# Widening the late-token share of the second gate half from 64 to 80 tokens, with eight-way packing and five scatter blocks

A Trainium2 kernel in raw Bass, reviewed for correctness before it was run.

## The reference

~~~python
import jax, jax.numpy as jnp
from jax import lax
import numpy as np
D_MODEL = 1024
BATCH = 1
SEQ = 256
DEPTH = 2
N_MIXERS = 2
N_CONV_LAYERS = (DEPTH + 1) // 2
N_POOL_LAYERS = DEPTH // 2
CONV_WIDTH = 3
POOL_WINDOWS = (2, 4, 8, 16)
N_POOL_GROUPS = len(POOL_WINDOWS)
POOL_GROUP_W = D_MODEL // N_POOL_GROUPS
N_KEYS = 128
N_EXPERTS = N_KEYS * N_KEYS
PEER_HEADS = 8
PEER_TOPK = 16
D_QUERY = 256
D_HALF = D_QUERY // 2
TOK_CHUNK = 128
N_MOD = 6
EPS = 1e-6
kernel_name = "hybrid_shortconv_pool_peer_adaln"
def rmsnorm(x, g):
    xf = x.astype(jnp.float32)
    y = xf * lax.rsqrt(jnp.mean(xf * xf, axis=-1, keepdims=True) + EPS)
    return (y * g.astype(jnp.float32)).astype(x.dtype)
def modulate(h, shift, scale):
    return h * (1.0 + scale[:, None, :]) + shift[:, None, :]
def short_conv_mixer(h, w_in, conv_w, w_out):
    S = h.shape[1]
    proj = h @ w_in
    b_gate, c_gate, u = jnp.split(proj, 3, axis=-1)
    v = c_gate * u
    vp = jnp.pad(v, ((0, 0), (CONV_WIDTH - 1, 0), (0, 0)))
    conv = conv_w[0] * vp[:, 0:S]
    for k in range(1, CONV_WIDTH):
        conv = conv + conv_w[k] * vp[:, k:k + S]
    return (b_gate * conv) @ w_out
def pool_mixer(h, w_in, w_grp, scale, w_out):
    B, S, D = h.shape
    u = (h @ w_in).reshape(B, S, N_POOL_GROUPS, POOL_GROUP_W)
    cs = jnp.cumsum(u.astype(jnp.float32), axis=1)
    t = jnp.arange(S)
    pooled = []
    for g, w in enumerate(POOL_WINDOWS):
        cg = cs[:, :, g]
        lag = jnp.pad(cg, ((0, 0), (w, 0), (0, 0)))[:, :S]
        cnt = jnp.minimum(t + 1, w).astype(jnp.float32)[None, :, None]
        pooled.append((cg - lag) / cnt)
    pooled = jnp.stack(pooled, axis=2).astype(u.dtype) - u
    z = jnp.einsum('bsgi,gio->bsgo', pooled, w_grp).reshape(B, S, D) * scale
    return z @ w_out
def peer_ffn(h, w_q, k1, k2, u_tab, v_tab):
    B, S, D = h.shape
    T = B * S
    ht = h.reshape(T, D)
    q = (ht @ w_q).reshape(T, PEER_HEADS, 2, D_HALF)
    s1 = jnp.einsum('thd,nd->thn', q[:, :, 0], k1)
    s2 = jnp.einsum('thd,nd->thn', q[:, :, 1], k2)
    v1, i1 = lax.top_k(s1, PEER_TOPK)
    v2, i2 = lax.top_k(s2, PEER_TOPK)
    cand = (v1[..., :, None] + v2[..., None, :]).reshape(T, PEER_HEADS, PEER_TOPK * PEER_TOPK)
    sc, flat = lax.top_k(cand, PEER_TOPK)
    e1 = jnp.take_along_axis(i1, flat // PEER_TOPK, axis=-1)
    e2 = jnp.take_along_axis(i2, flat % PEER_TOPK, axis=-1)
    idx = e1 * N_KEYS + e2
    gate = jax.nn.softmax(sc.astype(jnp.float32), axis=-1).astype(h.dtype)
    n_chunks = T // TOK_CHUNK
    def block(args):
        xc, ic, gc = args
        ug = u_tab[ic]
        act = jax.nn.gelu(jnp.einsum('td,thkd->thk', xc, ug), approximate=False)
        vg = v_tab[ic]
        return jnp.einsum('thk,thkd->td', gc * act, vg)
    out = lax.map(block, (ht.reshape(n_chunks, TOK_CHUNK, D),
                          idx.reshape(n_chunks, TOK_CHUNK, PEER_HEADS, PEER_TOPK),
                          gate.reshape(n_chunks, TOK_CHUNK, PEER_HEADS, PEER_TOPK)))
    return out.reshape(B, S, D)
def setup_inputs(seed: int = 0) -> dict:
    key = jax.random.key(seed)
    ks = jax.random.split(key, 20)
    D = D_MODEL
    nrm = lambda k, shape, s: jax.random.normal(k, shape, jnp.float32) * s
    inv = D ** -0.5
    return {
        "x": nrm(ks[0], (BATCH, SEQ, D), 1.0),
        "c": nrm(ks[1], (BATCH, D), 1.0),
        "norm1_g": 1.0 + nrm(ks[2], (DEPTH, D), 0.05),
        "norm2_g": 1.0 + nrm(ks[3], (DEPTH, D), 0.05),
        "w_mod": nrm(ks[4], (DEPTH, D, N_MOD * D), 0.5 * inv),
        "b_mod": nrm(ks[5], (DEPTH, N_MOD * D), 0.02),
        "conv_w_in": nrm(ks[6], (N_CONV_LAYERS, D, 3 * D), inv),
        "conv_w": nrm(ks[7], (N_CONV_LAYERS, CONV_WIDTH, D), CONV_WIDTH ** -0.5),
        "conv_w_out": nrm(ks[8], (N_CONV_LAYERS, D, D), inv),
        "pool_w_in": nrm(ks[9], (N_POOL_LAYERS, D, D), inv),
        "pool_w_grp": nrm(ks[10], (N_POOL_LAYERS, N_POOL_GROUPS, POOL_GROUP_W, POOL_GROUP_W), POOL_GROUP_W ** -0.5),
        "pool_scale": 1.0 + nrm(ks[11], (N_POOL_LAYERS, D), 0.1),
        "pool_w_out": nrm(ks[12], (N_POOL_LAYERS, D, D), inv),
        "peer_w_q": nrm(ks[13], (DEPTH, D, PEER_HEADS * D_QUERY), inv),
        "peer_k1": nrm(ks[14], (DEPTH, N_KEYS, D_HALF), D_HALF ** -0.5),
        "peer_k2": nrm(ks[15], (DEPTH, N_KEYS, D_HALF), D_HALF ** -0.5),
        "peer_u": nrm(ks[16], (DEPTH, N_EXPERTS, D), inv),
        "peer_v": nrm(ks[17], (DEPTH, N_EXPERTS, D), 0.5),
        "final_g": 1.0 + nrm(ks[18], (D,), 0.05),
    }
def reference(x, c, norm1_g, norm2_g, w_mod, b_mod, conv_w_in, conv_w, conv_w_out,
              pool_w_in, pool_w_grp, pool_scale, pool_w_out,
              peer_w_q, peer_k1, peer_k2, peer_u, peer_v, final_g):
    c_act = jax.nn.silu(c)
    for i in range(DEPTH):
        mod = c_act @ w_mod[i] + b_mod[i]
        sh1, sc1, g1, sh2, sc2, g2 = jnp.split(mod, N_MOD, axis=-1)
        h = modulate(rmsnorm(x, norm1_g[i]), sh1, sc1)
        j = i // N_MIXERS
        if i % N_MIXERS == 0:
            y = short_conv_mixer(h, conv_w_in[j], conv_w[j], conv_w_out[j])
        else:
            y = pool_mixer(h, pool_w_in[j], pool_w_grp[j], pool_scale[j], pool_w_out[j])
        x = x + g1[:, None, :] * y
        h = modulate(rmsnorm(x, norm2_g[i]), sh2, sc2)
        x = x + g2[:, None, :] * peer_ffn(h, peer_w_q[i], peer_k1[i], peer_k2[i], peer_u[i], peer_v[i])
    return rmsnorm(x, final_g)
_drawn_inputs = setup_inputs
def setup_inputs(seed=0):
    import zlib
    import numpy as np
    out = dict(_drawn_inputs(seed))
    spreads = {}
    factors = {}
    for name, (base, spread) in spreads.items():
        noise = np.random.default_rng([zlib.crc32(name.encode()), seed]).standard_normal(out[name].shape)
        drawn = base * np.exp(spread * noise) if base else spread * noise
        out[name] = __import__('jax').numpy.asarray(drawn.astype(out[name].dtype))
    for name, factor in factors.items():
        out[name] = (out[name] * factor).astype(out[name].dtype)
    return out
~~~

## The kernel before

This version passed the check below.

Parts that the change does not touch are left out, as marked.

~~~python
from contextlib import ExitStack
import concourse.bass as bass
from concourse import mybir
F32 = mybir.dt.float32
F32R = mybir.dt.float32r
BF16 = mybir.dt.bfloat16
U32 = mybir.dt.uint32
ALU = mybir.AluOpType
ACT = mybir.ActivationFunctionType
AX_X = mybir.AxisListType.X
P = 128
D = 1024
DC = D // P
T = 256
TC = T // P
LAYERS = 2
NEXT = 5
MODS = 6
HEADS = 8
KEYS = 128
TOPK = 16
HALF = KEYS // 2
EPS = 1e-6
RING = 4
AHEAD = 3
WINDOWS = (16, 8, 4, 2)
PAD = max(WINDOWS)
TAPS = 3
SET = 8
SETS = P // SET
PAIRS = SET // 2
LATE_T = 64
LATE_UP = 108
LATE_SETS = LATE_T // SET
LAYER_SETS = 2 * SETS - LATE_SETS
WAYS = 4
LATE_S = LATE_T * WAYS // P
LATE_K = TOPK // WAYS
LATE_GROUPS = HALF // 2
TURN = 76
FIRST_SET = 80
BANKS = 4
FOLDS = BANKS + KEYS - FIRST_SET
PARTS = 3
CHUNK = 1024
CHUNKS = KEYS * P // CHUNK
WRING = 4
WTILES = 2
GROUPS = KEYS // WTILES
LOWEST = -3.0e38
C_C, C_N1, C_N2 = 0, 8, 24
C_BM = 40
C_CW = C_BM + LAYERS * MODS * DC
C_PS = C_CW + TAPS * DC
C_FG = C_PS + DC
C_IOTA = C_FG + DC
C_EYE = C_IOTA + P
C_CNT = C_EYE + P
SMALL = C_CNT + len(WINDOWS) * PAD
HEAD = [(1, 0, 1), (1, 1, 1), (1, 2, 2), (1, 4, 2), (1, 6, 2), (0, 0, 2), (0, 2, 2), (0, 4, 2), (0, 6, 1), (0, 7, 1)]
STREAM = [[("conv_in", 24), ("conv_out", 8), ("query", 16), ("up", KEYS), ("down", KEYS)],
          [("pool_in", 8), ("pool_group", 4), ("pool_out", 8), ("query", 16), ("up", KEYS), ("down", KEYS)]]
def places():
    at, n = {}, 0
    for layer, runs in enumerate(STREAM):
        for name, tiles in runs:
            at[layer, name] = n
            n += tiles
    return at, n
class Steps:
    def __init__(self, eng, sem):
        self.eng, self.sem, self.n = eng, sem, 0
    def did(self, ins):
        ins.then_inc(self.sem, 1)
        self.n += 1
        return self.n
    def need(self, value):
        self.eng.wait_ge(self.sem, value)
    def link(self, ins):
        self.need(self.did(ins))
def program(nc, small, x_in, k_t, w_mod, conv_in, conv_out, query, up, down, pool_in, pool_group, pool_out,
            x_spill, out):
    AT, TILES = places()
    tiles_of = {("conv_in", 0): conv_in, ("conv_out", 0): conv_out, ("pool_in", 1): pool_in,
                ("pool_group", 1): pool_group, ("pool_out", 1): pool_out}
    for layer in range(LAYERS):
        for name, src in (("query", query), ("up", up), ("down", down)):
            tiles_of[name, layer] = src[layer]
    with ExitStack() as ctx:
        def sb(name, shape, dt):
            return ctx.enter_context(nc.sbuf_tensor(name, shape, dt))
        def sem(name):
            return ctx.enter_context(nc.semaphore(name))
        A = sb("acts", [P, KEYS * T], F32)
        raw = sb("raw", [P, RING, D], F32)
        high = [sb(f"high{s}", [P, DC, P], F32R) for s in range(RING)]
        low = [sb(f"low{s}", [P, DC, P], F32R) for s in range(RING)]
        mov = sb("mov", [P, DC, 2, T], F32R)
        mov_h, mov_l = mov[:, :, 0], mov[:, :, 1]
        sm = sb("sm", [P, SMALL], F32)
        mod = sb("mod", [P, MODS * DC], F32)
        gs = sb("gs", [P, DC], F32)
        cact = sb("cact", [P, DC], F32)
        ctmp = sb("ctmp", [P, DC], F32)
        ones = sb("ones", [P, P], F32)
        eps = sb("eps", [P, 1], F32)
        warm = sb("warm", [P, 1], F32)
        zeros = sb("zeros", [P, P], BF16)
        same32 = sb("same32", [P, P], F32)
        added = sb("added", [P, T], F32)
        GT0, DEST = added[:, 0:P], added[:, P:T].bitcast(U32)
        tok = sb("tok", [P, 1], F32)
        idx1 = sb("idx1", [P, P], BF16)
        idx2 = sb("idx2", [P, P], BF16)
        gate = sb("gate", [P, P // 2, PARTS, 2], BF16)
        wt = [added[:]] + [mov_h[:, RING + n].bitcast(F32) for n in range(WRING - 1)]
        table = [nc.dram_tensor(f"table{n}", (P * KEYS * P, 1), F32, kind="Internal").ap() for n in range(LAYERS)]
        rows = [v.rearrange("(p n) one -> p (n one)", p=P) for v in table]
        table2 = [nc.dram_tensor(f"late{n}", (P * KEYS * LATE_T, 1), F32, kind="Internal").ap() for n in range(LAYERS)]
        rows2 = [v.rearrange("(p n) one -> p (n one)", p=P) for v in table2]
        shelf = [nc.dram_tensor(f"shelf{n}", (LATE_S, P, 2 * P // WAYS), F32, kind="Internal").ap() for n in range(LAYERS)]
        wt2 = [mov_l[:, RING + n, 0:WTILES * LATE_T].bitcast(F32) for n in range(WRING)]
        hot1 = sb("hot1", [P, 2, PAIRS, PARTS, HALF, 2], BF16)
        hot2 = sb("hot2", [P, 2, PAIRS, P, 2], BF16)
        gate_rest = hot2[:].rearrange("p a b c d -> p (a b c d)").bitcast(F32)[:, 0:P]
        LN = P // WAYS
        spare = [gate[:, 0:LATE_T // 2].rearrange("p h n two -> p (h n two)").bitcast(F32)[:, 0:2 * LN],
                 idx1[:, 0:LATE_T].bitcast(F32), idx2[:, 0:LATE_T].bitcast(F32)]
        LATE_AT = [spare[0][:, 0:LN].bitcast(U32), spare[1].bitcast(U32)]
        LATE_GATE = [spare[0][:, LN:2 * LN], spare[2]]
        iota = sm[:, C_IOTA:C_IOTA + KEYS].bitcast(BF16).rearrange("p (n two) -> p n two", two=2)
        eye = sm[:, C_EYE:C_EYE + P]
        def part(a, n):
            return A[:, a:a + n]
        X = part(0, DC * T).rearrange("p (c t) -> p c t", c=DC)
        mtile = part(2048, 2 * D).rearrange("p (s n) -> p s n", s=2)
        ntile = part(10240, NEXT * D).rearrange("p (s n) -> p s n", s=NEXT)
        macc = part(4096, MODS * D).rearrange("p (m n) -> p m n", m=MODS)
        keys = part(15360, 2 * P).rearrange("p (s n) -> p s n", s=2)
        msum = part(16064, MODS * D // 32).rearrange("p (m n) -> p m n", m=MODS)
        B0 = HALF * T
        mhead = part(B0, 2 * DC * D).rearrange("p (m k n) -> p m k n", m=2, k=DC)
        xr = part(13312, DC * T).rearrange("p (c t) -> p c t", c=DC)
        SQ0 = 11264
        sq = part(SQ0, DC * T).rearrange("p (c t) -> p c t", c=DC)
        sd = part(10240, TC)
        rstd = part(10240 + TC, TC)
        total = part(10240 + 3 * T, T)
        diag = part(10240 + 2 * TC, T).rearrange("p (c t) -> p c t", c=TC)
        vp = part(B0, 2 * (T + 2)).rearrange("p (s t) -> p s t", s=2)
        cs = part(B0 + 1024, 2 * T).rearrange("p (s t) -> p s t", s=2)
        cv = part(B0 + 1536, 3 * T).rearrange("p (s t) -> p s t", s=3)
        Z = part(B0 + 2560, DC * T).rearrange("p (c t) -> p c t", c=DC)
        UP = part(B0 + 4864, DC * (PAD + T)).rearrange("p (c t) -> p c t", c=DC)
        W1 = part(B0 + 7168, 2 * (PAD + T)).rearrange("p (c t) -> p c t", c=2)
        W2 = part(B0 + 7936, 2 * (PAD + T)).rearrange("p (c t) -> p c t", c=2)
        WS = part(B0 + 8704, 2 * PAD).rearrange("p (c t) -> p c t", c=2)
        ROWS = TC * HEADS
        E = part(B0, TC * D).rearrange("p (tc n) -> p tc n", tc=TC)
        B1 = TURN * T
        Q = part(B1, 2 * HEADS * T).rearrange("p (n t) -> p n t", n=2 * HEADS)
        S = part(B1 + 4096, ROWS * 2 * KEYS)
        EQ = part(B1 + 8192, 2 * 2 * TOPK * TOPK)
        o = B1 + 9216
        SC = part(o, T)
        FL = part(o + 256, T).bitcast(U32)
        IDX = part(o + 512, 2 * T).bitcast(U32)
        LPLACE = part(o, P)
        PACK = part(o + 256, 2 * P).rearrange("p (q a n) -> p q a n", q=WAYS, a=2)
        AB = part(o + 1024, 4 * TOPK).bitcast(U32)
        EX = part(o + 1088, 2 * T)
        GT1 = part(o + 1600, P)
        PLACE = part(o + 1600 + P, TOPK)
        SUM = part(o + 1856, ROWS)
        RS = part(o + 1872, ROWS)
        twice = part(15616, KEYS).bitcast(BF16).rearrange("p (n two) -> p n two", two=2)
        nothing = hot2[:].rearrange("p a b c d -> p (a b c d)").bitcast(F32)
        own = part(15616 + KEYS, P)
        v16 = part(o + 1888, 4 * TOPK).rearrange("p (r s n) -> p r s n", r=2, s=2)
        s3 = part(o + 1952, 4 * KEYS).rearrange("p (r s n) -> p r s n", r=2, s=2)
        cand = part(o + 2464, 2 * TOPK * TOPK).rearrange("p (r n) -> p r n", r=2)
        cand2 = part(o + 2976, 2 * TOPK * TOPK).rearrange("p (r n) -> p r n", r=2)
        def psum(name, n):
            return ctx.enter_context(nc.psum_tensor(name, [P, n, 512], F32))
        ps = psum("ps", 2)
        gp = psum("gp", 2)
        acc = psum("acc", 4)
        raw_full = [sem(f"raw_full{s}") for s in range(RING)]
        high_ready = sem("high_ready")
        low_ready = sem("low_ready")
        product = sem("product")
        evac_dve = sem("evac_dve")
        evac_act = sem("evac_act")
        folded = sem("folded")
        block_left = sem("block_left")
        half_out = sem("half_out")
        small_in, x_in_s, keys_in = sem("small_in"), sem("x_in_s"), sem("keys_in")
        mhead_in = [sem(f"mhead_in{n}") for n in range(len(HEAD))]
        mtile_in = [sem(f"mtile_in{n}") for n in range(2)]
        shift2_in = [sem(f"shift2_in{n}") for n in range(2)]
        shift2_used = sem("shift2_used")
        mtile_used = sem("mtile_used")
        next_in = [sem(f"next_in{n}") for n in range(NEXT)]
        next_used = sem("next_used")
# ... lines 205 to 219 left out
        picked, landed, weighed = sem("picked"), sem("landed"), sem("weighed")
        zeroed = [sem(f"zeroed{n}") for n in range(LAYERS)]
        wt_in = [sem(f"wt_in{n}") for n in range(WRING)]
        packed, shelved, fetched = sem("packed"), sem("shelved"), sem("fetched")
        zeroed2 = [sem(f"zeroed2_{n}") for n in range(LAYERS)]
        late_in = [sem(f"late_in{n}") for n in range(LATE_S)]
        wt2_in = [sem(f"wt2_in{n}") for n in range(WRING)]
        weighed2 = sem("weighed2")
# ... lines 228 to 240 left out
        GROUP = range(AT[1, "pool_group"], AT[1, "pool_group"] + 4)
# ... lines 242 to 254 left out
        def _(sp):
# ... lines 256 to 262 left out
                    sp.wait_ge(low_ready, j + (n0 - RING + 1))
                src = tiles_of[name, layer]
                src = src[j] if static else src[bass.ds(j, 1)].rearrange("a p n -> (a p) n")
                sp.dma_start(tile_row(s), src).then_inc(raw_full[s], 16)
            def load_mod(layer, m, k, t, slot):
                sp.wait_ge(mtile_used, t + 1)
                sp.dma_start(mtile[:, slot], w_mod[layer, k * P:(k + 1) * P, m * D:(m + 1) * D]
                             ).then_inc(mtile_in[slot], 16)
            for n, (m, k, ks) in enumerate(HEAD):
                if n == 2:
                    sp.dma_start(A[:, 0:DC * T], x_in).then_inc(x_in_s, 16)
                if n == len(HEAD) - 2:
                    load(0, "conv_in", 0, 0)
                sp.dma_start(mhead[:, m, k:k + ks],
                             w_mod[0, k * P:(k + ks) * P, m * D:(m + 1) * D].rearrange("(k p) n -> p k n", p=P)
                             ).then_inc(mhead_in[n], 16)
            mods = [(m, k) for k in range(DC) for m in (2, 4)]
            behind = [3 + 3 * (u // 2) + 2 * (u % 2) for u in range(2 * DC)]
            shift2 = {10: 0, 18: 1, 24: 2, 25: 3, 27: 4, 28: 5, 30: 6, 31: 7}
            for t in range(1, 32):
                if t < 24:
                    load(0, "conv_in", t, t % RING)
                elif t < 32:
                    load(0, "conv_out", t - 24, t % RING)
                for u in range(2 * DC):
                    if behind[u] == t:
                        load_mod(0, *mods[u], u, u % 2)
                if t in shift2:
                    n = shift2[t]
                    sp.wait_ge(macc_done, 1)
                    if n >= 2:
                        sp.wait_ge(shift2_in[n % 2], (n // 2) * 16)
                    sp.dma_start(mhead[:, 1, n], w_mod[0, n * P:(n + 1) * P, 3 * D:4 * D]
                                 ).then_inc(shift2_in[n % 2], 16)
            def run(layer, name, tiles, first=0):
                with sp.Fori(0, tiles // RING) as i:
                    for s in range(RING):
                        load(layer, name, i * RING + (first + s), s)
            def clear(layer, at):
                cols = bass.ds(at, CHUNK) if not isinstance(at, int) else slice(at, at + CHUNK)
                sp.dma_start(rows[layer][:, cols], nothing).then_inc(zeroed[layer], 16)
            def clear_late(layer, n):
                at = HALF * LATE_T + n * CHUNK
                sp.dma_start(rows2[layer][:, at:at + CHUNK], nothing).then_inc(zeroed2[layer], 16)
            sp.wait_ge(const_ready, 5)
            for layer in range(LAYERS):
                if layer == 1:
                    run(1, "pool_in", 8)
                    for q in range(4):
                        sp.wait_ge(low_ready, GROUP[q] - RING + 1)
                        sp.dma_start(raw[:, q, 0:D // 2], pool_group[q][:, 0:D // 2]).then_inc(raw_full[q], 16)
                    run(1, "pool_out", 8)
                for j in range(16):
                    load(layer, "query", j, j % RING)
                    if j % 2:
                        k = j // 2
                        if layer == 0:
                            sp.wait_ge(shift2_used, k + 1)
                        else:
                            sp.wait_ge(z_ready, DC)
                        sp.dma_start(mhead[:, 1, k], w_mod[layer, k * P:(k + 1) * P, 5 * D:6 * D]
                                     ).then_inc(gate2_in[k], 16)
                    elif layer == 0:
                        clear(0, j // 2 * CHUNK)
                if layer == 0:
                    for j in range(8):
                        load(0, "up", j, j % RING)
                        clear(0, (8 + j) * CHUNK)
                    with sp.Fori(0, CHUNKS // 2) as i:
                        for s in range(RING):
                            load(0, "up", i * RING + (8 + s), s)
                            if s % 2:
                                clear(1, i * (2 * CHUNK) + s // 2 * CHUNK)
                    done = 8 + CHUNKS // 2 * RING
                    for n in range(LAYERS * LATE_T * HALF // CHUNK):
                        load(0, "up", done + n, n % RING)
                        clear_late(n % LAYERS, n // LAYERS)
                    done += LAYERS * LATE_T * HALF // CHUNK
                else:
                    done = 0
                run(layer, "up", LATE_UP - done, done)
                sp.wait_ge(shelved, 16 * LATE_S * (layer + 1))
                sp.wait_ge(hot1_ready, layer * LAYER_SETS + LATE_SETS)
                sp.dma_start(spare[0], shelf[layer][0]).then_inc(fetched, 16)
                for n in (1, 2):
                    sp.dma_start(spare[n], shelf[layer][1][:, (n - 1) * LN:n * LN]).then_inc(fetched, 16)
                run(layer, "up", KEYS - LATE_UP, LATE_UP)
                def fetch(i, s, free):
                    if free is not None:
                        sp.wait_ge(weighed, free)
                    n = WTILES * P
                    at = i * (WRING * n) + s * n
                    cols = bass.ds(at, n) if not isinstance(at, int) else slice(at, at + n)
                    sp.dma_start(wt[s], rows[layer][:, cols]).then_inc(wt_in[s], 16)
                for j in range(2 * RING):
                    load(layer, "down", j, j % RING)
                    if j == 0:
                        sp.wait_ge(landed, 16 * TOPK * HEADS * (layer + 1))
                    elif j == RING - 1:
                        sp.wait_ge(product, AT[layer, "down"] + RING)
                    for q in ({0: (0,), RING - 1: (1, 2, 3)}.get(j, ())):
                        fetch(0, q, layer * GROUPS - WRING + q + 1 if layer else None)
                with sp.Fori(0, (HALF - 2 * RING) // RING) as i:
                    for s in range(RING):
                        load(layer, "down", i * RING + (2 * RING + s), s)
                        fetch(i + 1, s, i * WRING + (layer * GROUPS + s + 1))
                for q in range(RING):
                    load(layer, "down", HALF + q, q)
                    fetch(GROUPS // WRING - 1, q, (layer + 1) * GROUPS - 2 * WRING + q + 1)
                sp.wait_ge(wl_ready, (2 * layer + 1) * HALF)
                sp.wait_ge(spilled, 16 * (layer + 1))
                sp.dma_start(A[:, 0:DC * T], x_spill).then_inc(reloaded, 16)
                if layer == 1:
                    run(1, "down", HALF - RING, HALF + RING)
                else:
                    sp.dma_start(keys, k_t[1]).then_inc(keys_in, 16)
                    for j in range(HALF):
                        if j >= RING:
                            load(0, "down", HALF + j, j % RING)
                        if j % 8 < NEXT:
                            t = j // 8 * NEXT + j % 8
                            m, k = t // DC, t % DC
                            sp.wait_ge(next_used, t + 1)
                            sp.dma_start(ntile[:, j % 8], w_mod[1, k * P:(k + 1) * P, m * D:(m + 1) * D]
                                         ).then_inc(next_in[j % 8], 16)
            for n in range(4):
                sp.wait_ge(xr_done, 4 * DC + 2 * n + 2)
                sp.dma_start(out[:, 2 * n * T:(2 * n + 2) * T],
                             A[:, B0 + 2 * n * T:B0 + (2 * n + 2) * T]).then_inc(stored, 16)
            sp.wait_ge(stored, 4 * 16)
        @block.gpsimd
        def _(pool):
            nc.gpsimd.memset(ones[:], 1.0).then_inc(const_ready, 1)
            nc.gpsimd.memset(eps[:], EPS).then_inc(const_ready, 1)
            nc.gpsimd.memset(zeros[:], 0.0).then_inc(const_ready, 1)
            nc.gpsimd.memset(macc[:, 2:MODS].rearrange("p m n -> p (m n)"), 0.0).then_inc(const_ready, 1)
            nc.gpsimd.memset(nothing, 0.0).then_inc(const_ready, 1)
            def add_gates(layer, p):
                pool.wait_ge(picked, layer * HEADS + p + 1)
                if layer or p:
                    pool.wait_ge(landed, 16 * TOPK * (layer * HEADS + p))
                for k in range(TOPK):
                    col = p * TOPK + k
                    nc.gpsimd.indirect_dma_start(
                        table[layer], bass.IndirectOffsetOnAxis(ap=DEST[:, col:col + 1], axis=0),
                        GT0[:, col:col + 1], None,
                        compute_op=ALU.add).then_inc(landed, 16)
            def add_late(layer, n, k):
                h, m = n // LATE_S, n % LATE_S
                if k == 0 and (layer or h):
                    pool.wait_ge(late_in[m], 16 * LATE_K * (layer * HEADS + h))
                col = h * LATE_K + k
                nc.gpsimd.indirect_dma_start(
                    table2[layer], bass.IndirectOffsetOnAxis(ap=LATE_AT[m][:, col:col + 1], axis=0),
                    LATE_GATE[m][:, col:col + 1], None,
                    compute_op=ALU.add).then_inc(late_in[m], 16)
            def fetch_late(layer, i, s, free):
                if free is not None:
                    pool.wait_ge(weighed2, free)
                n = WTILES * LATE_T
                at = i * (WRING * n) + (HALF * LATE_T + s * n)
                cols = bass.ds(at, n) if not isinstance(at, int) else slice(at, at + n)
                nc.gpsimd.dma_start(wt2[s], rows2[layer][:, cols]).then_inc(wt2_in[s], 16)
            for layer in range(LAYERS):
                pool.wait_ge(zeroed[layer], 16 * CHUNKS)
                for p in range(HEADS):
                    add_gates(layer, p)
                pool.wait_ge(landed, 16 * TOPK * HEADS * (layer + 1))
                pool.wait_ge(zeroed2[layer], 16 * (LATE_T * HALF // CHUNK))
                pool.wait_ge(fetched, 16 * 3 * (layer + 1))
                for n in range(LATE_S * HEADS):
                    for k in range(LATE_K):
                        add_late(layer, n, k)
                pool.wait_ge(product, AT[layer, "down"] + RING)
                for n in range(LATE_S):
                    pool.wait_ge(late_in[n], 16 * LATE_K * HEADS * (layer + 1))
                for s in range(WRING):
                    fetch_late(layer, 0, s, layer * LATE_GROUPS - WRING + s + 1 if layer else None)
                with pool.Fori(0, LATE_GROUPS // WRING - 1) as i:
                    for s in range(WRING):
                        fetch_late(layer, i + 1, s, i * WRING + (layer * LATE_GROUPS + s + 1))
        @block.scalar
        def _(act):
            act.sem_inc(evac_act, 2)
            act.sem_inc(evac_dve, 2)
            def round_tile(n, s):
                act.wait_ge(product, n + 1)
                nc.scalar.activation(taken_of(n, flat(high[s])), taken_of(n, tile_row(s)), ACT.Copy
                                     ).then_inc(high_ready, 1)
            def arrived(k, s):
                act.wait_ge(raw_full[s], k * 16)
            def ahead(i, n0, s):
                t = s + AHEAD
                arrived(i + (n0 // RING + t // RING + 1), t % RING)
                round_tile(i * RING + (n0 + t), t % RING)
            def second_half(i, n, bank_, to):
                act.wait_ge(product, i * RING + (n + 1 + RING))
                nc.scalar.activation(to, bank_[:, T:2 * T], ACT.Copy).then_inc(half_out, 1)
            def load_table(func):
                warm_count[0] += 1
                nc.scalar.activation(warm[:], eps[:], func).then_inc(warmed, 1)
                act.wait_ge(warmed, warm_count[0])
            warm_count = [0]
            def square(c):
                nc.scalar.activation(sq[:, c], X[:, c], ACT.Square).then_inc(sq_done, 1)
            def norm(k):
                if k == 0:
                    act.wait_ge(x_in_s, 16)
                    for c in range(DC):
                        square(c)
                elif k % 2:
                    act.dma_start(x_spill, flat2(X)).then_inc(spilled, 16)
                act.wait_ge(stat_done, k + 1)
                nc.scalar.activation(sd, gp[:, 0, 0:TC], ACT.Sqrt, bias=eps[:, 0:1],
                                     scale=1.0 / D).then_inc(sd_done, 1)
                if k == 4:
                    return
                if k == 0:
                    for n in range(AHEAD):
                        arrived(1, n)
                        nc.scalar.activation(flat(high[n]), tile_row(n), ACT.Copy).then_inc(high_ready, 1)
                shift = mod[:, (3 * (k % 2)) * DC:(3 * (k % 2) + 1) * DC]
                act.wait_ge(mod_taken, 4 * (2, 4, 6, 6)[k])
                for c in range(DC):
                    act.wait_ge(xr_done, DC * k + c + 1)
                    nc.scalar.activation(mov_h[:, c], xr[:, c], ACT.Identity,
                                         bias=shift[:, c:c + 1]).then_inc(mh_done, 1)
            def flat2(v):
                return v.rearrange("p c t -> p (c t)")
            def split_z(free, ready):
                for c in range(DC):
                    act.wait_ge(*free(c))
                    act.wait_ge(*ready(c))
                    nc.scalar.activation(mov_h[:, c], Z[:, c], ACT.Copy).then_inc(mh_done, 1)
            def only_round(n0, tiles):
                with act.Fori(0, tiles // RING) as i:
                    for s in range(RING):
                        ahead(i, n0, s)
            def conv_in_rounds(n0):
                for t in range(3 * DC - 1):
                    ahead(t // RING, n0, t % RING)
                    if t % 3 == 0:
                        act.wait_ge(evac_dve, 2 + t)
                        act.wait_ge(product, n0 + t + 1 + RING)
# ... lines 507 to 520 left out
            load_table(ACT.Sqrt)
            for layer in range(LAYERS):
                norm_k = 2 * layer
                norm(norm_k)
# ... lines 525 to 596 left out
                act.wait_ge(packed, layer + 1)
                for n in range(LATE_S):
                    t = LATE_T // LATE_S
                    act.dma_start(shelf[layer][n].rearrange("(q t) n -> t q n", q=WAYS),
                                  PACK[n * t:(n + 1) * t].rearrange("p q a n -> p q (a n)")).then_inc(shelved, 16)
                trips = (KEYS - FIRST_SET) // RING - 2
# ... lines 603 to 674 left out
        def _(dve):
# ... lines 676 to 828 left out
            def retrieval(layer, n0):
# ... lines 830 to 842 left out
                def numbers(p):
                    cols = slice(2 * p * TOPK, 2 * (p + 1) * TOPK)
                    two = SC[:, cols].rearrange("p (r k) -> p r k", r=2)
                    top, total_ = RS[:, 2 * p:2 * p + 2], SUM[:, 2 * p:2 * p + 2]
                    n = 2 * TOPK
# ... lines 848 to 865 left out
                    dve.wait_ge(soft_exp, HEADS * layer + p + 1)
                    summed = did(nc.vector.tensor_reduce(total_, two, AX_X, ALU.add))
                    yield
                    need(summed)
# ... lines 870 to 883 left out
                    for r, to in ((0, GT0), (1, GT1)):
                        nc.vector.tensor_tensor(to[:, one], two[:, r], top[:, r:r + 1].broadcast_to([P, TOPK]),
                                                ALU.mult)
                    need(placed)
# ... lines 888 to 972 left out
                if layer == 0:
                    for n in range(LAYERS):
                        dve.wait_ge(zeroed[n], 16 * CHUNKS)
                        dve.wait_ge(zeroed2[n], 16 * (LATE_T * HALF // CHUNK))
                nc.vector.tensor_copy(idx1[:], gp[:, 0, 0:P]).then_inc(turned_out, 1)
                nc.vector.tensor_copy(idx2[:], gp[:, 0, P:2 * P]).then_inc(turned_out, 1)
                full = gp[:, 1, 0:P].rearrange("p (h two) -> p h two", two=2)
                rest = gate_rest.rearrange("p (h two) -> p h two", two=2)
                link(nc.vector.tensor_copy(gate[:, :, 0], full))
                nc.vector.tensor_tensor(rest, full, gate[:, :, 0], ALU.subtract).then_inc(turned_out, 1)
                dve.wait_ge(turned_out, 3 * (layer + 1))
                link(nc.vector.tensor_copy(gate[:, :, 1], rest))
                link(nc.vector.tensor_tensor(rest, rest, gate[:, :, 1], ALU.subtract))
                link(nc.vector.tensor_copy(gate[:, :, 2], rest))
            def pack():
                t = slice(0, LATE_T)
                def ways(v):
                    return v[t].rearrange("p (h q k) -> p h q k", h=HEADS, q=WAYS)
                def to(a):
                    return PACK[t, :, a].rearrange("p q (h k) -> p h q k", h=HEADS)
                link(nc.vector.scalar_tensor_tensor(LPLACE[t], EX[t, T + P:2 * T], float(KEYS), EX[t, P:T],
                                                    ALU.mult, ALU.add))
                nc.vector.tensor_copy(to(1), ways(GT1))
                done = did(nc.vector.tensor_scalar(to(0).bitcast(U32), ways(LPLACE), float(LATE_T), tok[t, 0:1],
                                                   ALU.mult, ALU.add))
                need(done)
                dve.sem_inc(packed, 1)
            def hots(half, k):
                u = k % 2
                def over(v, n):
                    v = v[:, k * SET:(k + 1) * SET].rearrange("p (h two) -> p h two", two=2)
                    return v.unsqueeze(2).broadcast_to([P, PAIRS, n, 2])
                def number(a, b):
                    return iota[:, a:b].unsqueeze(1).broadcast_to([P, PAIRS, b - a, 2])
                eq = hot1[:, u, :, PARTS - 1]
                same = did(nc.vector.tensor_tensor(eq, number(half * HALF, (half + 1) * HALF), over(idx1, HALF),
                                                   ALU.is_equal))
                nc.vector.tensor_tensor(hot2[:, u], number(0, P), over(idx2, P), ALU.is_equal)
                need(same)
                parts = gate[:, k * PAIRS:(k + 1) * PAIRS].rearrange("p h n two -> p (h n) two")
                nc.vector.tensor_tensor(
                    hot1[:, u].rearrange("p h n e two -> p (h n) e two"),
                    eq.unsqueeze(2).broadcast_to([P, PAIRS, PARTS, HALF, 2]).rearrange("p h n e two -> p h n (e two)"),
                    parts.unsqueeze(2).broadcast_to([P, PAIRS * PARTS, HALF, 2]), ALU.mult).then_inc(hot1_ready, 1)
            def weigh(layer, half, k):
# ... lines 1018 to 1028 left out
            def weigh_late(layer, q):
                dve.wait_ge(wt2_in[q % WRING], 16 * (layer * (LATE_GROUPS // WRING) + q // WRING + 1))
                g0 = HALF + WTILES * q
                a = A[:, g0 * T:(g0 + WTILES) * T].rearrange("p (g t) -> p g t", t=T)[:, :, P:P + LATE_T]
                nc.vector.tensor_tensor(a, a, wt2[q % WRING].rearrange("p (g t) -> p g t", t=LATE_T),
                                        ALU.mult).then_inc(weighed2, 1)
            halves = [0]
# ... lines 1036 to 1039 left out
            def two_sets(half, k):
                for n in range(2):
                    weigh(layer, half, k + n)
                for n in range(2, 4):
                    if k + n < SETS:
                        hots(half, k + n)
            for layer in range(LAYERS):
                if layer == 0:
                    norm(0, lambda: finish_mod(0, 0, 1))
# ... lines 1049 to 1088 left out
                else:
# ... lines 1090 to 1092 left out
                    def window(g, w):
                        dve.wait_ge(evac_dve, 2 + 32 + 2 * g + 2)
                        src, span, spare = UP[:, 2 * g:2 * g + 2], 1, [W1, W2]
                        end = PAD + T
                        while span < w:
                            dst = spare[0]
                            lo = 2 * span - 1
                            link(nc.vector.tensor_tensor(dst[:, :, lo:end], src[:, :, lo:end],
                                                         src[:, :, lo - span:end - span], ALU.add))
                            src, span, spare = dst, 2 * span, spare[::-1]
                        u = UP[:, 2 * g:2 * g + 2]
                        z = Z[:, 2 * g:2 * g + 2]
# ... lines 1105 to 1161 left out
                for j in range(FIRST_SET, KEYS):
# ... lines 1163 to 1166 left out
                    if j == FIRST_SET + 16:
                        dve.wait_ge(shelved, 16 * LATE_S * (layer + 1))
                    slot(n0 + j)
                    fold(side(j - FIRST_SET), j * T).then_inc(folded, 1)
# ... lines 1171 to 1250 left out
        def _(pe):
# ... lines 1252 to 1364 left out
            def run(layer, name, tiles, evac, evac0, behind_norm=False):
# ... lines 1366 to 1376 left out
                if name != "query":
                    moved[0] += 1
            for layer in range(LAYERS):
                out_act = layer * (16 + KEYS)
                if layer == 0:
# ... lines 1382 to 1550 left out
def kernel(**inputs):
# ... lines 1552 to 1573 left out
    arrays = {
# ... lines 1575 to 1580 left out
        "query": np.stack([tiles(w) for w in a["peer_w_q"]]),
        "up": a["peer_u"].reshape(LAYERS, KEYS, P, DC, P).transpose(0, 1, 4, 3, 2).reshape(LAYERS, KEYS, P, D),
        "down": a["peer_v"].reshape(LAYERS, KEYS, P, D),
        "pool_in": pool_in,
        "pool_group": np.concatenate([grp, np.zeros_like(grp)], axis=2),
# ... lines 1586 to 1589 left out
    for name, v in arrays.items():
        arrays[name] = v = np.ascontiguousarray(v)
        args.append(nc.dram_tensor(name, v.shape, mybir.dt.from_np(v.dtype), kind="ExternalInput").ap())
    x_spill = nc.dram_tensor("x_spill", (P, DC * T), F32, kind="Internal").ap()
    out = nc.dram_tensor("out", (P, DC * T), F32, kind="ExternalOutput").ap()
# ... lines 1595 to 1599 left out
~~~

## The change

The change moves two more sets of eight tokens per layer off the one-hot matmul path for the upper half of the experts and onto the DRAM scatter table `table2`. Each late token's sixteen picks per head are now spread over eight partitions instead of four. That gives five full 128-partition blocks of sixteen tokens, each head taking two accumulating DMAs per block. The staging space is regrouped so that every block holds its addresses and gates side by side in columns of `gate`, `idx1` and `idx2` that are already used up. The clearing, the shelf reload and the point where the reload interrupts the weight stream are adjusted to match.

~~~diff
--- before.py
+++ after.py
@@ -28,13 +28,13 @@
 TAPS = 3
 SET = 8
 SETS = P // SET
 PAIRS = SET // 2
-LATE_T = 64
-LATE_UP = 108
+LATE_T = 80
+LATE_UP = 112
 LATE_SETS = LATE_T // SET
 LAYER_SETS = 2 * SETS - LATE_SETS
-WAYS = 4
+WAYS = 8
 LATE_S = LATE_T * WAYS // P
 LATE_K = TOPK // WAYS
 LATE_GROUPS = HALF // 2
 TURN = 76
@@ -123,12 +123,13 @@
         hot1 = sb("hot1", [P, 2, PAIRS, PARTS, HALF, 2], BF16)
         hot2 = sb("hot2", [P, 2, PAIRS, P, 2], BF16)
         gate_rest = hot2[:].rearrange("p a b c d -> p (a b c d)").bitcast(F32)[:, 0:P]
         LN = P // WAYS
-        spare = [gate[:, 0:LATE_T // 2].rearrange("p h n two -> p (h n two)").bitcast(F32)[:, 0:2 * LN],
-                 idx1[:, 0:LATE_T].bitcast(F32), idx2[:, 0:LATE_T].bitcast(F32)]
-        LATE_AT = [spare[0][:, 0:LN].bitcast(U32), spare[1].bitcast(U32)]
-        LATE_GATE = [spare[0][:, LN:2 * LN], spare[2]]
+        old = gate[:, 0:LATE_T // 2].rearrange("p h n two -> p (h n two)").bitcast(F32)
+        spare = [old[:, n * 2 * LN:(n + 1) * 2 * LN] for n in range(LATE_S - 2)]
+        spare += [v[:, 0:LATE_T].bitcast(F32)[:, 0:2 * LN] for v in (idx1, idx2)]
+        LATE_AT = [v[:, 0:LN].bitcast(U32) for v in spare]
+        LATE_GATE = [v[:, LN:2 * LN] for v in spare]
         iota = sm[:, C_IOTA:C_IOTA + KEYS].bitcast(BF16).rearrange("p (n two) -> p n two", two=2)
         eye = sm[:, C_EYE:C_EYE + P]
         def part(a, n):
             return A[:, a:a + n]
@@ -333,20 +334,20 @@
                             load(0, "up", i * RING + (8 + s), s)
                             if s % 2:
                                 clear(1, i * (2 * CHUNK) + s // 2 * CHUNK)
                     done = 8 + CHUNKS // 2 * RING
-                    for n in range(LAYERS * LATE_T * HALF // CHUNK):
+                    for n in range(3 * RING):
                         load(0, "up", done + n, n % RING)
-                        clear_late(n % LAYERS, n // LAYERS)
-                    done += LAYERS * LATE_T * HALF // CHUNK
+                        if n < LAYERS * LATE_T * HALF // CHUNK:
+                            clear_late(n % LAYERS, n // LAYERS)
+                    done += 3 * RING
                 else:
                     done = 0
                 run(layer, "up", LATE_UP - done, done)
                 sp.wait_ge(shelved, 16 * LATE_S * (layer + 1))
                 sp.wait_ge(hot1_ready, layer * LAYER_SETS + LATE_SETS)
-                sp.dma_start(spare[0], shelf[layer][0]).then_inc(fetched, 16)
-                for n in (1, 2):
-                    sp.dma_start(spare[n], shelf[layer][1][:, (n - 1) * LN:n * LN]).then_inc(fetched, 16)
+                for n in range(LATE_S):
+                    sp.dma_start(spare[n], shelf[layer][n]).then_inc(fetched, 16)
                 run(layer, "up", KEYS - LATE_UP, LATE_UP)
                 def fetch(i, s, free):
                     if free is not None:
                         sp.wait_ge(weighed, free)
@@ -428,9 +429,9 @@
                 for p in range(HEADS):
                     add_gates(layer, p)
                 pool.wait_ge(landed, 16 * TOPK * HEADS * (layer + 1))
                 pool.wait_ge(zeroed2[layer], 16 * (LATE_T * HALF // CHUNK))
-                pool.wait_ge(fetched, 16 * 3 * (layer + 1))
+                pool.wait_ge(fetched, 16 * LATE_S * (layer + 1))
                 for n in range(LATE_S * HEADS):
                     for k in range(LATE_K):
                         add_late(layer, n, k)
                 pool.wait_ge(product, AT[layer, "down"] + RING)
~~~

## The check

The check is the build for the chip, then a run in the instruction-level simulator with its race detector on. The run must end, and the outputs must be finite and agree with the reference within bounds. The ways it can end:

A. it passes
B. a data race: two accesses to the same memory (SBUF, PSUM or DRAM) that nothing orders, a PSUM bank conflict among them
C. a semaphore race: a wait that different increments can meet, or an increment or clear that is not ordered with a wait and can change what the wait sees
D. deadlock or hang: instructions wait on each other for ever, whether the build finds the cycle, the simulator stops, or the run times out
E. NaN or inf turns up in an output or on the way
F. wrong values: finite, but they differ from the reference by more than the check allows
G. a read of memory that was never written or still holds another tile's data, or an access out of bounds
H. the build refuses the kernel: no space, an operand or instruction that the hardware rules do not allow, or a check of the builder such as low-precision accumulation
I. the chip stops the program with an error

## The review, before the run

**Derived sizes.** `LATE_S` = 80·8/128 = 5, `LATE_K` = 2, `LN` = 16, `LATE_SETS` = 10 and `LAYER_SETS` = 22. All divisions are exact.

**Packing.** `PACK` keeps its 256 columns, now 8 ways × 2 × 16. `ways` splits 128 as 8·8·2, and `to(a)` splits 16 as 8 heads × 2, so addresses and gates share one order. The shelf store has t = 16, so "(q t) n -> t q n" is 8·16 = 128 rows. Five stores cover partitions 0..79, and every shelf row is written.

**Staging space.** `old` is 40·6 bf16 = 120 fp32 per partition, and three blocks of 32 use 96. `idx1[:, 0:80]` gives 40 fp32, of which 32 are used. The blocks do not overlap.

**Overwriting gate and idx.** The blocks lie in token columns below 80, which sets 0..9 read. SP waits for `hot1_ready` at `layer * LAYER_SETS + LATE_SETS`, which is 10 and then 32. The increment sits on the last instruction of `hots`, after the idx reads. Upper-half sets 10..15 read only columns 80..127. Before layer 1 rewrites these tensors, Pool has waited for all five `late_in`. Its `fetch_late` loads followed, and DVE waited on `wt2_in`.

**Scatter.** One DMA holds one head, one k, eight ways and sixteen tokens. Picks of one head are distinct, so its destinations are unique. The DMA engines page of the Trainium skill says that repeated indices within an accumulate lose additions, as do overlapping accumulates. Here k = 0 and k = 1 hit different experts and different m hit different tokens. The next head waits for `16 * LATE_K * (layer * HEADS + h)`, which is 32 per head per block and matches two DMAs.

**Index arithmetic.** The largest address is 16383·80 + 79 = 1310719. It is exact in fp32 and inside the table of 128·128·80.

**Semaphore totals.** `fetched` and `shelved` get 5·16 per layer, and both waits use `LATE_S`. `zeroed2` gets 5·16, since 80·64/1024 = 5, and ten of the twelve unrolled trips issue a clear. The clears cover columns 5120..10239, exactly the part that is fetched. First-half adds onto uncleared memory are unread, as before.

**Weight stream.** Layer 0 reaches `done` = 40 and then 52. The runs are 60 and 16 tiles, both multiples of `RING`, with slots aligned. Layer 1 runs 112 and 16. The last late clear goes with up tile 49, well before DVE waits for `zeroed2` near tile 80, so `nothing` is not overwritten early and that wait cannot block its own producer.

**Hang at the new stop.** SP halts with 112 up tiles issued until ten `hots` are done. Sets start at `FIRST_SET` = 80. Even if the sixteen sets spread evenly over the 48 steps, set 9 is built by about step 107. That needs no tile beyond 111. The `shelved` wait at step 96 depends on stores queued earlier by ScalarE.

**Fetch and weigh.** A group is 160 columns, and 32 groups make 5120. `wt2` now takes 160 of 256 columns in `mov_l[:, 4..7]`, behind the same `product` wait. `weigh_late` covers tokens P..P+79, and sets 10..15 cover the rest.

**Build.** Engine operands of 80 partitions start at partition 0. Only three semaphores are added, and SBUF allocation is unchanged.

**Least trust.** The unshown DVE and TensorE schedules must place six upper-half sets instead of eight. The parities hold (10, 16 and 22 are even), so the `hot1`/`hot2` buffers keep alternating. A schedule that assumed eight sets would hang or mis-weigh. The second doubt is an unseen user of `mov_l` columns 128..159. Nothing shown suggests either.

Chances: A 76%, B 6%, C 2%, D 7%, E 1%, F 4%, G 1%, H 2%, I 1%.

Forecast: A.

## The result

The version passed the check. It also gave the right result on a Trainium2 chip.

## An earlier try

An earlier version of this change failed with a data race:

~~~text
RaceCondition: Single-core race (core 0)
WRITE(raw) without proper synchronization with prior op WRITE(raw) that updates raw_full0 to 400, but this WRITE only waited on raw_full0 >= 384. Both are SDMA packets (numbered per (queue, engine) ring, over the whole run, in the order their producers registered them): prior is packets on HWDGE queue of SP (qSPDynamicHW) engines 0,1,2,3,4,5,6,7,8,9,10,11,12,13,14,15 (#180 on engine 0); current is packets on HWDGE queue of SP (qSPDynamicHW) engines 0,1,2,3,4,5,6,7,8,9,10,11,12,13,14,15 (#184 on engine 0): same ring (engine 0), but no packet from #180 up to (not including) #184 carries DMB or W [cut]
Prior Instruction I-345 :  SP DMACopy wait:S[low_ready]>=93 out=[dt.float32@raw_set:[[4096, 128], [1, 1024]]] in=[dt.float32@up_set+6291456:[[1024, 128], [1, 1024]]] queue=qSPDynamicHW mode=Copy oob_is_err=True cce_op=AluOpType.bypass single_packet=False ant_dge_precooked=True  update:S[raw_full0]+=16
[cut]
~~~

From that version to this one:

~~~diff
--- before.py
+++ after.py
@@ -329,22 +329,23 @@
                     for j in range(8):
                         load(0, "up", j, j % RING)
                         clear(0, (8 + j) * CHUNK)
                     with sp.Fori(0, CHUNKS // 2) as i:
                         for s in range(RING):
                             load(0, "up", i * RING + (8 + s), s)
                             if s % 2:
                                 clear(1, i * (2 * CHUNK) + s // 2 * CHUNK)
                     done = 8 + CHUNKS // 2 * RING
-                    for n in range(LAYERS * LATE_T * HALF // CHUNK):
+                    for n in range(3 * RING):
                         load(0, "up", done + n, n % RING)
-                        clear_late(n % LAYERS, n // LAYERS)
-                    done += LAYERS * LATE_T * HALF // CHUNK
+                        if n < LAYERS * LATE_T * HALF // CHUNK:
+                            clear_late(n % LAYERS, n // LAYERS)
+                    done += 3 * RING
                 else:
                     done = 0
                 run(layer, "up", LATE_UP - done, done)
                 sp.wait_ge(shelved, 16 * LATE_S * (layer + 1))
                 sp.wait_ge(hot1_ready, layer * LAYER_SETS + LATE_SETS)
                 for n in range(LATE_S):
                     sp.dma_start(spare[n], shelf[layer][n]).then_inc(fetched, 16)
                 run(layer, "up", KEYS - LATE_UP, LATE_UP)
                 def fetch(i, s, free):
~~~

## Which parts matter

Each of these was run through the same check:

- the change without its part at lines 32 to 36 (from `LATE_T = 64`) of the kernel before: was refused by the build ("IndexError: slice (Some(0), Some(64), None) for dimension 1 is out of range [0, 32] for [128, 32] /   line 1596, in kernel: program(nc, *args, x_spill, out) /   line 129, in program: spare += [v[:, 0:LATE_T].bitcast(F32)[:, 0:2 * LN] for v in (idx1, idx2)]")
- the change without its part at lines 346 to 348 (from `sp.dma_start(spare[0], shelf[layer][0]).then_inc(fetched, 16)`) of the kernel before: was refused by the build ("AssertionError: in_.size() = 2048, out.size() = 4096 in_.shape = (128, 16), out.shape = (128, 32) /   line 1597, in kernel: program(nc, *args, x_spill, out) /   line 255, in program: @block.sync")
- the change without its part at lines 432 to 432 (from `pool.wait_ge(fetched, 16 * 3 * (layer + 1))`) of the kernel before: failed with a semaphore race ("SemaphoreRace: Pool (I-1666) waits for semaphore $178 fetched >= 48, which can be met by SP (I-405) (incremented it to 16), SP (I-406) (incremented it to 32), SP (I-407) (incremented it to 48) and also by SP (I-407) (incremented it to 48), SP (I-408) (incremented it to 64), SP (I-409) (incremented it to 80): on hardware the wait may pass after either.")

## Why

**Weight stream into `raw`.** This is the place an earlier try decided. There the loop ran `LAYERS * LATE_T * HALF // CHUNK` trips, which at `LATE_T = 80` is 10, and so `done` went from 40 to 50. `run` then issued `load(layer, name, i * RING + (first + s), s)` with `first` = 50, so tile 50 went into slot 0 although 50 % 4 is 2.

The tool's prior write reads at `up_set+6291456`. One tile is 128·1024 elements, so that is up tile 48. It has n = 8 in the loop and belongs in slot 0. Its stream number is 48 + 48 = 96, which agrees with `wait:S[low_ready]>=93`, and it is the 25th load of slot 0, raising `raw_full0` to 400. Stream tile 98 would wait for `low_ready` 95. That covers slot 0 only through stream tile 92, the 24th load, hence 384. The report cuts the second instruction; naming it tile 50 is an inference, and the numbers fit it.

Now `for n in range(3 * RING)` keeps `done` at 52. The remaining 60 and 16 tiles are whole trips and every tile meets its own slot. The old size gave 8 trips by luck of `LATE_T = 64`. In the earlier try 62 // 4 would also have left two tiles out; that consequence was not run.

**Late clears.** `if n < LAYERS * LATE_T * HALF // CHUNK` keeps ten clears, five per layer, matching `16 * (LATE_T * HALF // CHUNK)` = 80. Without the guard, n = 10 and 11 would address columns from 10240, past the end of a row of `rows2` (not run).

**Reload of the shelf.** Five DMAs per layer fill five blocks of 32 columns, and Pool waits for `16 * LATE_S * (layer + 1)`, which is 80 in layer 0 and 160 in layer 1. With the old `16 * 3` left in, the run failed with a semaphore race: 48 can be met by different sets of the five increments. With the old three DMAs left in, the build refused 2048 elements against 4096. With the old constants, the slice to 64 of a 32-column view was refused.

**Overwriting `gate`, `idx1`, `idx2`.** Three blocks fill 96 fp32 of `gate`, which is 32 token pairs, and the other two fill 64 bf16 columns of each index tensor. All lie in tokens 0..63. SP waits for `hot1_ready` at `layer * LAYER_SETS + LATE_SETS`, ten sets into the layer, and the increment sits on the last instruction of `hots`. The upper-half sets that still run read tokens from 80 up. A wait below eight sets would not by itself keep the reload off data still being read (not run).

**Accumulating scatter.** Within one head the picks are distinct experts, and a block holds sixteen tokens of its own, so the two DMAs of a head do not meet. Two heads of one token may choose the same expert. `pool.wait_ge(late_in[m], 16 * LATE_K * (layer * HEADS + h))` orders them, 32 per head. The DMA page of the Trainium skill says that a write, another accumulate's included, is lost when it lands between an accumulate's read and its write. Dropping that wait was not run.

**What is not settled.** No run shows whether `LATE_UP = 112` was needed or whether 108 would also do. The shown DVE and TensorE code is partial, so its schedule for six upper-half sets rests on the pass itself.

## On a chip

This version gave the right result on a Trainium2 chip, but a correct run shows no more than the timings it happened to meet. One risk is in accumulating DMAs to the same bytes, which by the DMA page of the Trainium skill can lose additions when unordered; in the code the `late_in` waits order them.

## The review in hindsight

The forecast was right, and the deciding step was "The runs are 60 and 16 tiles, both multiples of `RING`, with slots aligned." That is the property the earlier try lacked, where `done` was 50. The counts for `fetched`, "5·16 per layer, and both waits use `LATE_S`", also name what the run with the old `16 * 3` wait got wrong.

Two points were looser than they read. "The blocks lie in token columns below 80" is true but not tight: only 96 of the 120 fp32 columns of `old` and 32 of the 40 in each index tensor's view are used, so the blocks end at token 63 and the wait for ten sets has two sets to spare. The hang estimate, "Even if the sixteen sets spread evenly over the 48 steps", assumes a schedule that the lines shown do not give; the pass supports the outcome, not the estimate.

## What to carry to other kernels

When a size changes, check every loop whose trip count comes from it and that also advances a ring: a next loop that numbers its slots from zero and runs whole trips, as `run` does here, needs a starting count that is a multiple of the ring depth, and a total that divides by it. When DMAs are added under one semaphore, recount every wait on it, because a wait at a partial total can be met by different increments. Where heads or blocks accumulate into one DRAM table, order those that can hit the same row by a completion wait, and check that indices within one DMA are unique.
